# A change to a kernel

A Trainium2 kernel in Tile. Each change is traced through the code before it is run; then its result is given, and at the end why.

## The inputs

From the reference program:

~~~python
D_MODEL = 1024
BATCH = 1
SEQ = 512
DEPTH = 1
CTX_LEN = 256
GRID_W = 64
RET_W = D_MODEL // 2
RET_HEADS = 4
RET_HEAD_DIM = RET_W // RET_HEADS
FOURIER_W = D_MODEL - RET_W
FOURIER_GROUPS = 4
FOURIER_GROUP_DIM = FOURIER_W // FOURIER_GROUPS
MIX_W = RET_W + FOURIER_W
IN_W = 4 * RET_W + FOURIER_W
D_FF = ((8 * D_MODEL // 3 + 127) // 128) * 128
CONV_WIDTH = 3
CHUNK = 128
ROPE_BASE = 10000.0
NORM_EPS = 1e-6
N_MOD = 6
CONV_WIDTH_2 = D_MODEL // 2
CONV_KERNEL = 31
N_HEADS = 8
HEAD_DIM = 64
ATT_WIDTH = N_HEADS * HEAD_DIM
N_BRANCH = 2
D_FF_2 = -(-8 * D_MODEL // (3 * 256)) * 256
IN_COLS = 2 * CONV_WIDTH_2 + 3 * ATT_WIDTH + N_BRANCH * D_MODEL
Q_BLOCK = 128
EPS = 1e-6
_drawn_inputs = setup_inputs
def setup_inputs(seed=0):
    out = dict(first_inputs(seed))
    for name, value in second_inputs(seed + 1).items():
        if name != "x":
            out[name + "_2"] = value
    return out
def setup_inputs(seed=0):
    import zlib
    import numpy as np
    out = dict(_drawn_inputs(seed))
    spreads = {}
    factors = {'conv_b': 5.012,
     'pre_mix_g_2': 5.974,
     'post_mix_g_2': 6.766,
     'pre_ffn_g_2': 16.84,
     'post_ffn_g_2': 29.122,
     'conv_b_2': 8.0,
     'conv_ln_g_2': 29.369,
     'conv_ln_b_2': 28.141}
    for name, (base, spread) in spreads.items():
        noise = np.random.default_rng([zlib.crc32(name.encode()), seed]).standard_normal(out[name].shape)
        drawn = base * np.exp(spread * noise) if base else spread * noise
        out[name] = __import__('jax').numpy.asarray(drawn.astype(out[name].dtype))
    for name, factor in factors.items():
        out[name] = (out[name] * factor).astype(out[name].dtype)
    return out
~~~

## The kernel

This version passes the check below. Parts that the changes do not touch are left out, as marked.

~~~python
import math
import numpy as np
import concourse.bass as bass
import concourse.tile as tile
from concourse import mybir
F32 = mybir.dt.float32
F32R = mybir.dt.float32r
BF16 = mybir.dt.bfloat16
AF = mybir.ActivationFunctionType
ALU = mybir.AluOpType
AX = mybir.AxisListType
P = 128
SEQ, D, CTX = 512, 1024, 256
D_FF = 2816
CK = 31
# ... lines 16 to 22 stand in the diff
PRE = 0
SLOTS = {3: 2, 4: 2, 5: 2, 6: 2, 7: 2, 8: 2}
AH = (1, 0, 2)
FINE = 2
SEGS = (4, 4, 4, 4, 6)
AFTER = (1, 1, 1, 1, 5)
WAIT = (3, 3, 3, 3)
EXTRA = lambda full: {[n for n, e in enumerate(full) if e[3] == k][3] for k in ('out','wo')}
ADA_A, ADA_B = 6, 3
def constants():
    f = np.float32
    c = {}
    c["ident"] = np.eye(P, dtype=f)
    i = np.arange(P)
    lower = (i[:, None] >= i[None, :]).astype(f)
    c["tri"] = np.concatenate([-lower, lower], axis=1)
    m, q = i[:, None], i[None, :]
    c["dpos"] = np.concatenate(
        [np.maximum(q - m, 0), np.maximum(m - q, 0), np.broadcast_to(q + 1, (P, P)), np.broadcast_to(P - q, (P, P))],
        axis=1,
    ).astype(f)
    c["ppos"] = np.stack([127 - i, i, 255 - i, 127 - i, i, 128 + i, 0 * i + 128, 0 * i], axis=1).astype(f)
    t = np.arange(SEQ)
    freqs = (f(10000.0) ** (-np.arange(32, dtype=f) / f(32))).astype(f)
    ang = np.concatenate(
        [(t // 64).astype(f)[:, None] * freqs, (t % 64).astype(f)[:, None] * freqs], axis=1
    ).astype(f)
    cos, sin = np.cos(ang).astype(f), np.sin(ang).astype(f)
    c["rope"] = np.ascontiguousarray(np.concatenate([cos, sin], axis=1))
    tt = t.astype(np.int64)
    kc, ks = np.arange(257), np.arange(1, 256)
    angc = 2 * np.pi * ((tt[:, None] * kc[None]) % SEQ) / SEQ
    angs = 2 * np.pi * ((tt[:, None] * ks[None]) % SEQ) / SEQ
    c["dft_l"] = (np.concatenate([np.cos(angc), np.sin(angs)], axis=1) / np.sqrt(SEQ)).astype(f)
    ae = 2 * np.pi * ((i[:, None] * i[None]) % P) / P
    c["dft_d"] = (np.concatenate([np.cos(ae), np.sin(ae)], axis=1) / np.sqrt(P)).astype(f)
    return c
class Kernel:
    def __init__(self, nc, tc, d, sb, cpool, psp, dram):
# ... lines 62 to 69 stand in the diff
    def ps(self, shape=(P, 512)):
        return self.psp.tile(list(shape), F32, tag="ps", name=self.nm("ps"))
    def t2(self, shape=(P, 512), dt=F32):
        return self.sb.tile(list(shape), dt, tag="t2", bufs=8, name=self.nm("t2"))
    def s8(self, shape, dt=F32):
        return self.sb.tile(list(shape), dt, tag="s8", bufs=10, name=self.nm("s8"))
    def sm(self, shape, dt=F32):
        return self.sb.tile(list(shape), dt, tag="sm", bufs=8, name=self.nm("sm"))
# ... lines 78 to 81 left out
        return self.cp.tile(list(shape), dt, tag=n, name=n, bufs=1)
    def mm3(self, out, lh, ll, rh, rl, start, stop):
        mm = self.nc.tensor.matmul
        mm(out, lh, rh, start=start, stop=False)
        mm(out, ll, rh, start=False, stop=False)
        mm(out, lh, rl, start=False, stop=stop)
# ... lines 88 to 97 stand in the diff
        if wait == 0:
            self._advance(item)
        return item
    def _advance(self, item):
        while item[0] <= 0:
            if item[2]:
                with self.tc.high_priority(offset=item[2]):
                    w = next(item[1], None)
            else:
                w = next(item[1], None)
            if w is None:
                item[0] = None
                self.live.remove(item)
# ... lines 111 to 121 stand in the diff
                self._advance(item)
    def finish(self, *items):
        while any(i[0] is not None for i in items):
            self.tick()
    def flush_background(self):
        for steps in (self.bg, self.bg2):
            while steps:
                steps.pop(0)()
    def dense(self, out, parts):
        n, cost = len(parts), 0
        for i, (lh, ll, rh, rl) in enumerate(parts):
            self.mm3(out, lh, ll, rh, rl, i == 0, i == n - 1)
            cost += out.shape[-1]
            if cost >= 2048:
                cost = 0
                self.tick()
    def set_stream(self, order, ahead=2):
        self.order, self.ready, self.pos, self.done, self.ahead = order, {}, 0, 0, ahead
    def _emit(self, i):
        nc = self.nc
        kind, src, shape, extra = self.order[i]
        raw = self.sb.tile([P, 2048], F32, tag="raw", bufs=2, name=self.nm("raw"))
        rv = raw.rearrange("p (a b) -> p a b", a=shape[0])
        if kind == "w2":
            rv = raw.rearrange("p (a t b) -> p a t b", a=shape[0], t=2)
            for t in range(2):
                nc.sync.dma_start(out=rv[:, :, t, :], in_=src[t])
        else:
            nc.sync.dma_start(out=rv, in_=src)
        if kind == "ada":
            extra(raw)
            return
        if i in self.extra:
            hi, lo = self.s8([P, 2048], F32R), self.s8([P, 2048], F32R)
        else:
            hi = self.sb.tile([P, 2048], F32R, tag="wh", bufs=3, name=self.nm("wh"))
            lo = self.sb.tile([P, 2048], F32R, tag="wl", bufs=3, name=self.nm("wl"))
# ... lines 159 to 165 stand in the diff
            lo.rearrange("p (a b) -> p a b", a=a),
        )
    def chunk(self, key, ahead=None):
        while self.order[self.pos][0] == "ada":
            if self.done <= self.pos:
                self._emit(self.pos)
                self.done = self.pos + 1
            self.pos += 1
        i = self.pos
        assert self.order[i][3] == key, (self.order[i][3], key)
        self.pos += 1
        self.prefetch(self.ahead if ahead is None else ahead)
        return self.ready.pop(i)
    def prefetch(self, want):
        j = i = self.pos - 1
        while j < len(self.order):
# ... lines 182 to 185 left out
            if j >= self.done:
                self._emit(j)
                self.done = j + 1
            j += 1
    def ada_block(self, w, b, sv, col, kind, dst, mul_):
        nc = self.nc
        st = {}
        def step(raw, c):
            r = raw.rearrange("p (j f) -> p j f", j=2)
            if c == 0:
                st["acc"] = self.sb.tile([P, 1024], F32, tag="adaacc", bufs=1, name=self.nm("adaacc"))
                nc.gpsimd.memset(st["acc"], 0.0)
                nc.gpsimd.dma_start(out=st["acc"][0:1, :], in_=b[:, col : col + 1024])
                st["dst"] = dst()
                st["mul"] = mul_() if kind == "G" else None
                if kind == "G":
                    nc.gpsimd.dma_start(out=st["dst"], in_=st["mul"][0].partition_broadcast(P))
            acc = st["acc"]
            for jj in range(2):
                j = 2 * c + jj
                nc.vector.scalar_tensor_tensor(acc, r[:, jj], sv[:, j : j + 1], acc, op0=ALU.mult, op1=ALU.add)
            if c < 3:
                return
# ... lines 209 to 220 stand in the diff
                    nc.tensor.matmul(pg, self.ones, lo, start=False, stop=True)
# ... lines 222 to 238 stand in the diff
            for c in range(4)
        ]
    def square(self, src, ss, i, n):
        nc = self.nc
        junk = self.sb.tile([P, 512], BF16, tag="junk", bufs=1, name=self.nm("junk"))
        nc.scalar.activation(junk[:, : src.shape[-1]], src, AF.Square, accum_out=ss[:, 1 + i : 2 + i])
# ... lines 245 to 249 left out
    def power(self, ss):
        r = self.sm([P, 1])
        self.nc.gpsimd.tensor_tensor(r, ss[:, 0:1], self.mhalf, op=ALU.pow)
        return r
    def rstd(self, srcs, n):
        ss = self.sm([P, 4])
        for i, s in enumerate(srcs):
            self.square(s, ss, i, n)
        return self.power(ss)
    def post_norm(self, yG, ss, xt):
        r = self.power(ss)
        for hf in range(2):
            sl = slice(hf * 512, hf * 512 + 512)
            self.nc.vector.scalar_tensor_tensor(xt[:, sl], yG[hf], r, xt[:, sl], op0=ALU.mult, op1=ALU.add)
    def pre_norm(self, xt, tt, A, B, hh, hl, wait):
# ... lines 265 to 267 left out
        for hf in range(2):
            xn = self.t2()
            nc.vector.tensor_scalar(xn, xt[:, hf * 512 : hf * 512 + 512], r, None, op0=ALU.mult)
            xns.append(xn)
        yield wait
        for hf in range(2):
            xn = xns[hf]
            ps = self.ps()
            for q in range(4):
                nc.tensor.transpose(ps[:, q * P : q * P + P], xn[:, q * P : q * P + P], self.ident)
            h = xn
            for q in range(4):
                k = hf * 4 + q
                sl = slice(q * P, q * P + P)
                if hf == 0:
                    nc.scalar.activation(h[:, sl], ps[:, sl], AF.Identity, scale=A[:, k : k + 1], bias=B[:, k : k + 1])
                else:
                    nc.vector.tensor_scalar(
                        h[:, sl], ps[:, sl], A[:, k : k + 1], B[:, k : k + 1], op0=ALU.mult, op1=ALU.add
                    )
            hv = h.rearrange("p (k t) -> p k t", k=4)
            ks = slice(hf * 4, hf * 4 + 4)
            ts = slice(tt * P, tt * P + P)
            self.split(hv, hh[:, ks, ts], hl[:, ks, ts], eng="act")
    def load_x(self, src):
        self.x = [self.s8([P, 2, D]) for _ in range(2)]
        for i in range(2):
            self.nc.gpsimd.dma_start(
                out=self.x[i], in_=src[i * 256 : i * 256 + 256, :].rearrange("(t p) c -> p t c", p=P))
    def xt(self, tt):
        return self.x[tt // 2][:, tt % 2, :]
    def new_h(self):
        self.hh = self.sb.tile([P, 8, 512], F32R, tag="hh", bufs=1, name=self.nm("hh"))
        self.hl = self.sb.tile([P, 8, 512], F32R, tag="hl", bufs=1, name=self.nm("hl"))
    def columns(self, parts, eng):
        nc = self.nc
        n = sum(r for _, r, _ in parts)
        rows = self.t2([P, P])
        at = 0
        for name, r, src in parts:
            eng.dma_start(out=rows[at : at + r, :], in_=src)
            at += r
        yield 6
        ps = self.ps()
        nc.tensor.transpose(ps[:, :n], rows[:n, :], self.ident[:n, :n])
        t = self.const([P, n], name="cols")
        nc.vector.tensor_copy(t, ps[:, :n])
        at = 0
        for name, r, _ in parts:
            self.cols[name] = t[:, at : at + r]
            at += r
    def rows_of(self, name, lo=None, hi=None):
# ... lines 320 to 322 left out
        if lo is not None:
            ap = ap[:, lo:hi]
        return ap.rearrange("o (r p) -> (o r) p", p=P)
    def build(self):
        nc, d = self.nc, self.d
        self.cols = {}
        self.ident = self.const([P, P], name="ident")
        x0 = [self.s8([P, 2, D]) for _ in range(2)]
        xc = self.s8([P, 2, D])
# ... lines 332 to 336 left out
        self.onesf = self.const([P, P], name="onesf")
        nc.gpsimd.memset(self.onesf, 1.0)
        self.ones = self.const([P, P], F32R, name="ones")
        nc.gpsimd.tensor_copy(self.ones, self.onesf)
        g1 = self.spawn(self.columns(
# ... lines 342 to 347 left out
        def ada_load(k2):
            out = []
            for base in (1024, 0):
                if k2 % 2 == 0:
                    raw = self.s8([P, 8, 256])
                else:
                    raw = self.sb.tile([P, 8, 256], F32, tag="raw", bufs=2, name=self.nm("raw"))
# ... lines 355 to 358 left out
        def ada_mm(k2, raws):
            ps = self.ps()
            for n, raw in enumerate(raws):
# ... lines 362 to 366 left out
                hi = self.sb.tile([P, 8, 256], F32R, tag="wh", bufs=3, name=self.nm("wh"))
                lo = self.sb.tile([P, 8, 256], F32R, tag="wl", bufs=3, name=self.nm("wl"))
# ... lines 369 to 408 left out
        def norm_in(xt, tt, ctx):
            r = self.rstd([xt[:, 0:512], xt[:, 512:1024]], D)
            for hf in range(2):
# ... lines 412 to 416 left out
                pv = ps.rearrange("p (k t) -> p k t", k=4)
                ts = slice(tt * P, tt * P + P)
                dst = xnTc[:, hf * 4 : hf * 4 + 4, ts] if ctx else xnT[hf][:, :, ts]
# ... lines 420 to 423 left out
        for tt in range(2):
# ... lines 425 to 427 left out
        for tt in range(2, 4):
            norm_in(x0[tt // 2][:, tt % 2, :], tt, False)
        self.new_h()
        hh, hl = self.hh, self.hl
# ... lines 432 to 434 left out
        def modulate0(k, ctx):
            h = self.t2([P, 256 if ctx else 512])
            src = xnTc[:, k, :] if ctx else xnT[k // 4][:, k % 4, :]
# ... lines 438 to 443 left out
        def ada_tr(k2, pa):
# ... lines 445 to 452 left out
            ks = slice(2 * k2, 2 * k2 + 2)
            bb = cols["bada"][:, 8 + 2 * k2 : 10 + 2 * k2].unsqueeze(2).to_broadcast([P, 2, 2])
            nc.vector.tensor_tensor(A0[:, ks], m[:, 0:2], bb, op=ALU.add)
            gb = cols["g1"][:, ks].unsqueeze(2).to_broadcast([P, 2, 2])
            nc.vector.scalar_tensor_tensor(A0[:, ks], A0[:, ks], 1.0, gb, op0=ALU.add, op1=ALU.mult)
            bb = cols["bada"][:, ks].unsqueeze(2).to_broadcast([P, 2, 2])
            nc.vector.tensor_tensor(B0[:, ks], m[:, 2:4], bb, op=ALU.add)
        acc = [None] * 6
        wks = [wk, None]
        def keys(ks, which):
            for k in ks:
                if k == 4 and wks[1] is None:
                    wks[1] = self.chunk("k")
                wh, wl = wks[k // 4]
                for a in which:
                    if acc[a] is None:
                        acc[a] = self.ps()
                    ts = slice((a % 4) * P, (a % 4) * P + P)
                    lh, ll = (hh, hl) if a < 4 else (hch, hcl)
                    self.mm3(acc[a], lh[:, k, ts], ll[:, k, ts], wh[:, k % 4, :], wl[:, k % 4, :], k == 0, k == 7)
        LAT, CT = (0, 1, 2, 3), (4, 5)
        for k2 in range(4):
            ks = (2 * k2, 2 * k2 + 1)
            if k2 == 2:
                self.rows = self.s8([P, 2, 1024])
            pa = pas[k2] if k2 < len(pas) else ada_mm(k2, raws[k2])
            if k2 < 3 and len(raws) == k2 + 1:
                raws.append(ada_load(k2 + 1))
# ... lines 481 to 483 left out
            for k in ks:
# ... lines 485 to 491 left out
            for k in ks:
# ... lines 493 to 496 left out
        self.mixer1(hh, hl, hch, hcl, acc)
# ... lines 498 to 500 left out
    def late_columns(self):
        ro, g = self.rows_of, self.nc.gpsimd
        cwv = ro("conv_w")
        for parts in (
# ... lines 505 to 510 left out
        ):
            self.spawn(self.columns(parts, g))
    def make_stream(self):
        d, vec, cols = self.d, self.vec, self.cols
        def b512(w, k0, c0):
            return w.rearrange("(k p) f -> p k f", p=P)[:, k0 : k0 + 4, c0 : c0 + 512]
# ... lines 517 to 524 left out
        w_in2, w_o2 = d["w_in_2"][0], d["w_o_2"][0]
        wfi, wfo = d["w_ffn_in_2"][0], d["w_ffn_out_2"][0]
        order = []
        def add(kind, src, shape, key):
            order.append((kind, src, shape, key))
        for nm_, c0 in (("k", 512), ("v", 1024), ("f", 2048)):
            for c in range(2):
                add("w", b512(w_in, 4 * c, c0), (4, 512), nm_)
        add("w", d["dft_l"].rearrange("(k p) f -> p k f", p=P), (4, 512), "dft")
        for nm_, c0 in (("q", 0), ("g", 1536)):
            for c in range(2):
                add("w", b512(w_in, 4 * c, c0), (4, 512), nm_)
        for hf in range(2):
            for c in (1, 0):
                add("w", b512(w_out, 4 * c, hf * 512), (4, 512), "out")
        self.segs = []
        i = 0
        for n in SEGS:
            self.segs.append(list(range(i, i + n)))
            i += n
        def ffn_order(wu, wd):
            for s, seg in enumerate(self.segs):
                for j, t in enumerate(seg):
                    add("w2", apair(wu, t * P, D_FF + t * P), (8, 256), "up")
                    if s > 0 and j == self.down_after(s):
                        for t2_ in self.segs[s - 1][::2]:
                            add("w", b1024(wd, t2_), (2, 1024), "down")
            for t2_ in self.segs[-1][::2]:
                add("w", b1024(wd, t2_), (2, 1024), "down")
# ... lines 554 to 565 stand in the diff
                add("w", a256(w_in2, 3584 + j * 256), (8, 256), s_)
            elif s_[:2] == "yc":
                add("w", b512(d["w_conv_out_2"][0], 0, j * 512), (4, 512), s_)
            else:
                add("w", b512(d["w_att_out_2"][0], 0, j * 512), (4, 512), s_)
        for hf in range(2):
            for c in range(2):
                add("w", b512(w_o2, 4 * c, hf * 512), (4, 512), "wo")
# ... lines 574 to 582 left out
        ad += one(4096, "A", const(vec["Af"]), col("gf1")) + one(3072, "B", const(vec["Bf"]), None)
        ad += one(5120, "G", Gf, const(d["g_ffn_post"]))
        ad += two(1024, "A", const(vec["A1"]), col("g12")) + two(0, "B", const(vec["B1"]), None)
        ad += two(4096, "A", const(vec["A2"]), col("g22")) + two(3072, "B", const(vec["B2"]), None)
        ad += two(2048, "G", Ga, const(d["post_mix_g_2"]))
        last = two(5120, "G", Gf, const(d["post_ffn_g_2"]))
        ffn2 = [n for n, e in enumerate(order) if e[3] == "up"][22]
        keys_ = [e[3] for e in order]
        out0, up0, u0 = keys_.index("out"), keys_.index("up"), keys_.index("u")
        slots = dict(SLOTS)
        first, end = up0 + ADA_A, u0 - ADA_B
        for i in range(24):
# ... lines 595 to 601 stand in the diff
            full.append(e)
            for _ in range(slots.get(n, 0)):
                full.append(ad.pop(0))
        self.set_stream(full)
        self.extra = EXTRA(full)
        kk = [e[3] if e[0] != "ada" else None for e in full]
        n2 = [n for n, k in enumerate(kk) if k == "wo"][-1]
# ... lines 609 to 615 stand in the diff
    def mixer1(self, hh, hl, hch, hcl, acc):
        nc, d, cols = self.nc, self.d, self.cols
        dec = self.const([P, 8], name="dec")
        nc.gpsimd.dma_start(out=dec[:, 0:4], in_=d["ret_decay_fwd"][0].partition_broadcast(P))
        nc.gpsimd.dma_start(out=dec[:, 4:8], in_=d["ret_decay_bwd"][0].partition_broadcast(P))
        ppos = self.const([P, 8], name="ppos")
        nc.gpsimd.dma_start(out=ppos, in_=d["ppos"])
        tab = self.s8([P, 4, 512])
# ... lines 624 to 629 left out
        dpos = self.t2()
        nc.gpsimd.dma_start(out=dpos, in_=d["dpos"])
        dd = self.t2([P, 256])
        nc.gpsimd.dma_start(out=dd, in_=d["dft_d"])
        lg = self.const([P, 8], name="lg")
        t = self.sm([P, 8])
# ... lines 636 to 643 left out
        for i, (l, p) in enumerate(((lgf, 0), (lgb, 1), (lgf, 2), (lgf, 3), (lgb, 4), (lgb, 5), (lgf, 6), (lgb, 6))):
# ... lines 645 to 655 left out
        self.split(dd, ddh, ddl)
        hv = lambda ap: ap.rearrange("p (h c) -> p h c", h=4)
        def bc(ap, n):
            return ap.unsqueeze(2).to_broadcast([P, 4, n])
        def apply_rope(dst, ps, tt, scale):
            s = self.t2()
            nc.scalar.activation(s, ps, AF.Copy, scale=scale)
            v = s.rearrange("p (h s c) -> p h s c", h=4, s=2)
            cos = cosT[:, tt, :].unsqueeze(1).unsqueeze(1).to_broadcast([P, 4, 2, 64])
            sn = sinT[:, tt, :].unsqueeze(1).unsqueeze(1).to_broadcast([P, 4, 2, 64])
            m2 = self.t2()
            m2v = m2.rearrange("p (h s c) -> p h s c", h=4, s=2)
            nc.gpsimd.tensor_tensor(m2v, v[:, :, ::-1, :], sn, op=ALU.mult)
            nc.vector.tensor_tensor(dst.rearrange("p (h s c) -> p h s c", h=4, s=2), v, cos, op=ALU.mult)
            dv = dst.rearrange("p (h s c) -> p h s c", h=4, s=2)
            nc.vector.tensor_tensor(dv[:, :, 0], dv[:, :, 0], m2v[:, :, 0], op=ALU.subtract)
            nc.vector.tensor_tensor(dv[:, :, 1], dv[:, :, 1], m2v[:, :, 1], op=ALU.add)
        kk = self.s8([P, 4, 512])
        ckv = self.s8([P, 2, 2, 512])
        for a in range(2):
            nc.scalar.copy(ckv[:, a, 0, :], acc[4 + a])
        for a in range(4):
            apply_rope(kk[:, a, :], acc[a], a, 1.0)
        def proj(w, tt, lh=hh, ll=hl):
            ps = self.ps()
            ts = slice(tt * P, tt * P + P)
            self.dense(ps, [
                (lh[:, k, ts], ll[:, k, ts], w[k // 4][0][:, k % 4, :], w[k // 4][1][:, k % 4, :]) for k in range(8)])
            return ps
        vv = self.s8([P, 4, 512])
        w = [self.chunk("v") for _ in range(2)]
        for tt in range(2):
            nc.scalar.copy(ckv[:, tt, 1, :], proj(w, tt, hch, hcl))
        sf = self.const([P, 4, P], name="sf")
        def context():
            for dr in range(2):
                kws = []
                for a in range(2):
                    kw = self.t2()
                    nc.vector.tensor_tensor(hv(kw), hv(ckv[:, a, 0, :]), bc(wts[:, 2 + 2 * dr + a, :], P), op=ALU.mult)
                    kws.append(kw)
                yield 4
                ps = self.ps()
                for h in range(4):
                    hs = slice(h * P, h * P + P)
                    for a in range(2):
                        nc.tensor.matmul(ps[:, hs], kws[a][:, hs], ckv[:, a, 1, hs], start=(a == 0), stop=(a == 1))
                nc.scalar.copy(sf if dr == 0 else stb[:, 3], hv(ps))
        stb = self.s8([P, 4, 4, P])
        ctx = self.spawn(context())
        for tt in range(4):
            nc.scalar.copy(vv[:, tt, :], proj(w, tt))
        def state(dr, n):
            z = self.t2()
            nc.vector.tensor_tensor(hv(z), hv(kk[:, n, :]), bc(wts[:, dr, :], P), op=ALU.mult)
            yield 1
            ps = self.ps()
            for h in range(4):
                hs = slice(h * P, h * P + P)
                nc.tensor.matmul(ps[:, hs], z[:, hs], vv[:, n, hs], start=True, stop=True)
            yield ps
        def backward():
            for n in (3, 2, 1):
                s = state(1, n)
                yield next(s)
# ... lines 721 to 728 left out
        for tt in range(4):
# ... lines 730 to 759 left out
        def chunk(n):
# ... lines 761 to 771 left out
            st = state(0, n) if n < 3 else None
# ... lines 773 to 810 left out
            ts = slice(n * P, n * P + P)
# ... lines 812 to 814 left out
        for tt in range(4):
# ... lines 816 to 820 left out
        for tt in range(4):
# ... lines 822 to 826 left out
    def out_proj(self, key, mh, ml, order, G, A, B, needs=()):
# ... lines 828 to 831 left out
        w.append(self.chunk(key, ahead=0))
        self.h_ready = [None] * 4
        for group in ((0, 1), (2, 3)):
            for hf in range(2):
                for tt in group:
# ... lines 837 to 839 left out
                    ts = slice(tt * P, tt * P + P)
# ... lines 841 to 859 left out
    def up(self, ps, w, t, hh, hl, cs=slice(0, 512), nk=8):
        wh, wl = w
        fs = slice(t * P, t * P + P)
        self.dense(ps[:, cs], [(wh[:, k, fs], wl[:, k, fs], hh[:, k, cs], hl[:, k, cs]) for k in range(nk)])
# ... lines 864 to 875 left out
    def ffn(self, blk):
        nc, cols = self.nc, self.cols
        hh, hl = self.hh, self.hl
# ... lines 879 to 893 left out
        def act(pa, pb, t, gh, gl):
# ... lines 895 to 897 left out
            else:
                a, b = self.t2(), pb
                nc.scalar.activation(a, pa, AF.Silu)
            nc.vector.tensor_tensor(a, a, b, op=ALU.mult)
            self.split(a, gh, gl)
        def down(s, g):
            seg = self.segs[s]
            w = [self.chunk("down") for _ in seg[::2]]
# ... lines 906 to 908 left out
            for tt in range(4):
                ss, yG = self.ssb([P, 4]), []
                for hf in range(2):
                    ps = self.ps()
                    ts, cs = slice(tt * P, tt * P + P), slice(hf * 512, hf * 512 + 512)
                    self.dense(ps, [
                        (g[i][0][:, ts], g[i][1][:, ts], w[i // 2][0][:, i % 2, cs], w[i // 2][1][:, i % 2, cs])
                        for i in range(len(seg))])
                    yy = y[tt // 2][:, tt % 2, cs]
                    if s == 0:
                        nc.scalar.copy(yy, ps)
                    else:
                        nc.vector.tensor_tensor(yy, ps, yy, op=ALU.add)
                    if last:
                        self.square(yy, ss, hf, D)
                        yG.append(self.t2())
                        (nc.vector if tt == 3 else nc.gpsimd).tensor_tensor(yG[hf], yy, G[:, cs], op=ALU.mult)
                if last:
# ... lines 927 to 929 left out
                    if blk == 1:
                        nc.scalar.dma_start(out=self.xs[tt * P : tt * P + P, :], in_=xt)
                        self.h_ready.append(self.spawn(
                            self.pre_norm(xt, tt, self.vec["A1"], self.vec["B1"], self.hh, self.hl, WAIT[tt]), urgent=URGENT))
# ... lines 934 to 936 left out
        for s, seg in enumerate(self.segs):
            gh, gl = self.s8([P, 4, 512], F32R), self.s8([P, 4, 512], F32R)
            g = [(gh[:, i, :], gl[:, i, :]) for i in range(4)]
            if len(seg) > 4:
                gm = self.s8([P, 4, 512], F32R)
                g += [(gm[:, i, :], gm[:, 2 + i, :]) for i in range(2)]
            if s == 0:
                self.up_first("up", lambda i, pa, pb: act(pa, pb, seg[i], *g[i]))
            for j in range(2 if s == 0 else 0, len(seg)):
                w = self.chunk("up")
                pa, pb = self.ps(), self.ps()
                self.up(pa, w, 0, hh, hl)
                self.up(pb, w, 1, hh, hl)
# ... lines 950 to 957 left out
    def mixer2(self):
        nc, d, cols = self.nc, self.d, self.cols
        hh, hl = self.hh, self.hl
        u = self.s8([P, 4, 512])
        ca = self.s8([P, 4, 512])
        half = self.sb.tile([P, 1024], F32, tag="adaacc", bufs=1, name=self.nm("taps"))
        def conv_steps(j):
            cw = lambda k: cols["cw2"][:, k * 4 + j : k * 4 + j + 1]
            def first():
                if j == 3:
                    nc.scalar.activation(
                        ca[:, j, :], u[:, j, :], AF.Identity, scale=cw(CK - 1), bias=cols["cb2"][:, j : j + 1])
                    return
                nc.vector.tensor_scalar(
                    ca[:, j, :], u[:, j, :], cw(CK - 1), cols["cb2"][:, j : j + 1], op0=ALU.mult, op1=ALU.add)
            def tap(sh):
                w = cw(CK - 1 - sh)
                if j == 3:
                    m = half[:, sh % 2 * 512 : sh % 2 * 512 + SEQ - sh]
                    nc.scalar.activation(m, u[:, j, : SEQ - sh], AF.Identity, scale=w)
                    nc.gpsimd.tensor_tensor(ca[:, j, sh:], ca[:, j, sh:], m, op=ALU.add)
                    return
                nc.vector.scalar_tensor_tensor(
                    ca[:, j, sh:], u[:, j, : SEQ - sh], w, ca[:, j, sh:], op0=ALU.mult, op1=ALU.add)
            return [first] + [(lambda sh=sh: tap(sh)) for sh in range(1, CK)]
        last = {}
        def ev_u(j, pv, pg):
            s = self.t2()
            last["sig"] = nc.scalar.activation(s, pg, AF.Sigmoid)
            nc.vector.tensor_tensor(u[:, j, :], pv, s, op=ALU.mult)
            if j < 3:
                self.bg += conv_steps(j)
            else:
                self.bg2 = conv_steps(j)
        self.rate = RATE
        self.up_first("u", ev_u)
        for j in range(2, 4):
            w = self.chunk("u")
            pv, pg = self.ps(), self.ps()
# ... lines 997 to 1010 stand in the diff
        nc.vector.tensor_copy(tri, nt)
        ntri, msk = tri[:, 0], tri[:, 1]
        nbig = self.const([P, P], F32R, name="nbig")
        nc.vector.tensor_scalar(nbig, self.ident, -1e30, None, op0=ALU.mult)
        nones = self.const([P, P], F32R, name="nones")
        nc.vector.tensor_scalar(nones, self.onesf, -1.0, None, op0=ALU.mult)
# ... lines 1017 to 1022 stand in the diff
                ps = self.ps()
                self.up(ps, w, t, hh, hl)
                nc.scalar.activation(dst[:, j, :], ps, AF.Copy, scale=sc)
        def gcs(j):
            if j % 2 == 0:
                gc[j // 2] = self.s8([P, 4, 512])
            w = self.chunk(f"gc{j}")
            for t in range(2):
                ps = self.ps()
                self.up(ps, w, t, hh, hl)
                n = 2 * j + t
                nc.vector.tensor_copy(gc[n // 4][:, n % 4, :], ps)
# ... lines 1035 to 1037 left out
        def head(h):
            j, b = h // 2, slice(64 * (h % 2), 64 * (h % 2) + 64)
            zs = [self.ps(), self.ps(), self.ps()]
            for i in (1, 3, 2, 0):
                u_, c0, c1 = AT[i]
                mm(zs[u_][:, c0:c1], kT[b, j, i * P : i * P + P], qT[b, j, i * P : 512], start=i < 3)
                mm(zs[u_][:, c0 : c0 + P], nbig, msk, start=False)
            L = [None] * 3
            for u_ in (1, 2, 0):
                n = WD[u_]
                t = self.t2()
                act(t[:, :n], zs[u_][:, :n], AF.Abs)
                act(t[:, :n], t[:, :n], AF.Exp, scale=-1.0)
                act(t[:, :n], t[:, :n], AF.Ln, bias=1.0)
                nc.vector.scalar_tensor_tensor(t[:, :n], zs[u_][:, :n], 0.0, t[:, :n], op0=ALU.max, op1=ALU.add)
                lh, ll = self.t2(dt=F32R), self.t2(dt=F32R)
                self.split(t[:, :n], lh[:, :n], ll[:, :n], eng="dve")
                L[u_] = (lh, ll)
            yield 3
            for i in (3, 2, 1, 0):
                u_, c0, c1 = AT[i]
                for i2 in range(3, i - 1, -1):
                    u2, d0, d1 = AT[i2]
                    for pc in L[u2]:
                        mm(zs[u_][:, c1 - (d1 - d0) : c1], ntri if i2 == i else nones, pc[:, d0:d1], start=False)
            a = [None] * 3
            for u_ in (2, 1, 0):
                n = WD[u_]
                t = self.t2()
                act(t[:, :n], zs[u_][:, :n], AF.Exp)
                ah, al = self.t2(dt=F32R), self.t2(dt=F32R)
                self.split(t[:, :n], ah[:, :n], al[:, :n])
                a[u_] = (ah, al)
            yield 2
            ps = self.ps()
            vs = slice(j * P, j * P + P)
            for i in range(4):
                u_, c0, c1 = AT[i]
                self.mm3(ps[:, i * P : 512], vh[:, i, vs], vl[:, i, vs], a[u_][0][:, c0:c1], a[u_][1][:, c0:c1],
                         i == 0, i == 3)
            self.split(ps[b, :], oTh[b, j, :], oTl[b, j, :])
        with self.tc.issue_after(last["sig"].ins):
            table = nc.scalar.preload_act_table_set("natural_log_exp_and_others")
# ... lines 1081 to 1111 stand in the diff
            for j in range(4):
# ... lines 1113 to 1122 stand in the diff
                tv, pv.rearrange("p (k c) -> p k c", k=4), self.ident.unsqueeze(1).to_broadcast([P, 4, P]), op=ALU.mult)
            v = self.sm([P, 8])
# ... lines 1125 to 1131 stand in the diff
                    pr[:, k * P : k * P + P], v[:, 4 + k : 5 + k].to_broadcast([P, P]), self.ident, start=True, stop=True)
# ... lines 1133 to 1144 stand in the diff
            with self.tc.issue_after(last["exp"].ins):
                last["silu"] = nc.scalar.activation(
# ... lines 1147 to 1156 stand in the diff
            for t in range(2):
                ps = self.ps()
                self.up(ps, w, t, hh, hl)
                s = self.t2()
                with self.tc.issue_after(last["silu"].ins):
                    nc.scalar.activation(s, ps, AF.Sigmoid)
# ... lines 1163 to 1168 stand in the diff
                self.up(ps, w, q, oTh, oTl, nk=4)
                s = sg[t]
# ... lines 1171 to 1177 stand in the diff
                ps = self.ps()
# ... lines 1179 to 1186 stand in the diff
        self.load_x(self.xs)
        merge(1, w, 3, gates(3))
        self.out_proj("wo", mh, ml, (0, 1), self.rows[:, 0, :], self.vec["A2"], self.vec["B2"])
def tile_kernel(nc, tc, d):
    with (
        tc.tile_pool(name="cst", bufs=1) as cst,
        tc.tile_pool(name="sb", bufs=1) as sb,
# ... lines 1194 to 1204 left out
def kernel(**inputs):
# ... lines 1206 to 1210 left out
    for name, a in named:
        arrays[f"in_{name}"] = a
        d[name] = nc.dram_tensor(f"in_{name}", a.shape, mybir.dt.from_np(a.dtype), kind="ExternalInput").ap()
    d["out"] = nc.dram_tensor("out_0", _OUT[0], mybir.dt.from_np(np.dtype(_OUT[1])), kind="ExternalOutput").ap()
# ... lines 1215 to 1218 left out
~~~

## The check

Each version is built for the chip and then run in the instruction-level simulator with its race detector on. The run must end, and the outputs must be finite and agree with the reference within bounds. A version can fail by a data race, a semaphore race, a deadlock, NaN or inf, wrong values, a read of memory that it has not written, or a refusal by the build. The simulator fills memory that was never written with NaN and refuses most reads of bytes that still belong to an earlier tile. Tile gives a tile its slot at its first write; tiles of one tag take their slots in the order in which the code first writes them, while other ready work may be reordered; a deadlock over slots is found when the kernel is built.

## Change 1, to the kernel above

~~~diff
--- before.py
+++ after.py
@@ -16,7 +16,14 @@
 EPS = 1e-6
 RS = 128.0 ** -0.5
 URGENT = 400
-RATE = 3
+RATE = 1
+RA, RB = (8,0,2), (5,1,5)
+LNW = 0
+LNP = 4
+LN1, LN2, LN3 = 1, 2, 2
+HU, LU = 0, 0
+ATT = 'qk0 v2 qk1 gc0 qk2 gc1 qk3 gc2 gc3 ga0 ga1'
+HEADS = {'qk0': 0, 'v2': 1, 'qk1': 2, 'gc0': 3, 'qk2': 4, 'gc1': 5, 'qk3': 6, 'gc2': 7}
 SMALL = 'sync'
 SMALL2 = 'gpsimd'
 DORD = 'v x0 x1 X1 a0 k c'.split()
@@ -62,8 +69,8 @@
         self.nc, self.tc, self.d = nc, tc, d
         self.sb, self.cp, self.psp, self.dram = sb, cpool, psp, dram
         self.n = 0
-        self.bg, self.bg2, self.rate = [], [], 0
-        self.live = []
+        self.bg, self.bg2, self.rate, self.credit = [], [], 0, 0
+        self.live, self.blocks = [], 0
     def nm(self, s):
         self.n += 1
         return f"{s}_{self.n}"
@@ -88,10 +95,10 @@
     def split(self, src, hi, lo, eng="act"):
         nc = self.nc
         if eng == "act":
-            nc.scalar.copy(hi, src)
+            a = nc.scalar.copy(hi, src)
         else:
-            nc.vector.tensor_copy(hi, src)
-        nc.vector.tensor_tensor(lo, src, hi.bitcast(F32), op=ALU.subtract)
+            a = nc.vector.tensor_copy(hi, src)
+        return a, nc.vector.tensor_tensor(lo, src, hi.bitcast(F32), op=ALU.subtract)
     def spawn(self, gen, wait=0, urgent=0):
         item = [wait, gen, urgent]
         self.live.append(item)
@@ -111,11 +118,13 @@
                 return
             item[0] += w
     def tick(self):
-        for _ in range(self.rate):
-            if self.bg:
-                self.bg.pop(0)()
-        if self.bg2:
-            self.bg2.pop(0)()
+        self.credit += self.rate
+        n, self.credit = int(self.credit), self.credit % 1
+        for steps, n, at in ((self.bg, n, 1), (self.bg2, self.rate and 1, 0)):
+            for step in steps[:n]:
+                with self.tc.issue_after(self.anchor[at].ins):
+                    step()
+            del steps[:n]
         for item in list(self.live):
             if item[0] is not None:
                 item[0] -= 1
@@ -159,7 +168,7 @@
         pieces = FINE if i in self.fine else 1
         for n in range(pieces):
             sl = slice(n * 2048 // pieces, (n + 1) * 2048 // pieces)
-            self.split(raw[:, sl], hi[:, sl], lo[:, sl])
+            self.anchor = self.split(raw[:, sl], hi[:, sl], lo[:, sl])
         a = shape[0]
         self.ready[i] = (
             hi.rearrange("p (a b) -> p a b", a=a),
@@ -209,12 +218,20 @@
             self.spawn(reduce(acc))
         def reduce(acc):
             dst = st["dst"]
-            yield 8
-            mul = mul_() if kind == "A" else None
+            parts = []
+            self.blocks += 1
+            early = self.blocks <= 3
+            R0, R1, R2 = RA if early else RB
+            yield R0
             for hf in range(2):
-                hi, lo = self.t2(dt=F32R), self.t2(dt=F32R)
-                self.split(acc[:, hf * 512 : hf * 512 + 512], hi, lo)
-                yield 2
+                if hf == 0 or not R1:
+                    for h2 in range(2) if R1 else (hf,):
+                        hi, lo = self.t2(dt=F32R), self.t2(dt=F32R)
+                        self.split(acc[:, h2 * 512 : h2 * 512 + 512], hi, lo)
+                        parts.append((hi, lo))
+                    yield R2
+                mul = mul_() if kind == "A" else None
+                hi, lo = parts[hf]
                 if kind == "G":
                     pg = self.ps()
                     nc.tensor.matmul(pg, self.ones, hi, start=True, stop=False)
@@ -222,17 +239,32 @@
                     sl = slice(hf * 512, hf * 512 + 512)
                     nc.vector.tensor_tensor(dst[:, sl], pg, dst[:, sl], op=ALU.mult)
                     continue
-                ps = self.ps()
-                for q in range(4):
-                    o = ps[:, 2 * q : 2 * q + 2]
-                    nc.tensor.matmul(o, hi[:, q * P : q * P + P], self.ones[:, 0:2], start=True, stop=False)
-                    nc.tensor.matmul(o, lo[:, q * P : q * P + P], self.ones[:, 0:2], start=False, stop=True)
+                if early:
+                    ps = self.ps()
+                    for q in range(4):
+                        o = ps[:, 2 * q : 2 * q + 2]
+                        nc.tensor.matmul(o, hi[:, q * P : q * P + P], self.ones[:, 0:2], start=True, stop=False)
+                        nc.tensor.matmul(o, lo[:, q * P : q * P + P], self.ones[:, 0:2], start=False, stop=True)
+                    ks = slice(hf * 4, hf * 4 + 4)
+                    if kind == "A":
+                        nc.vector.scalar_tensor_tensor(
+                            dst[:, ks], ps[:, 0:8:2], 1.0, mul[:, ks], op0=ALU.add, op1=ALU.mult)
+                    else:
+                        nc.vector.tensor_copy(dst[:, ks], ps[:, 0:8:2])
+                    continue
+                ps, t, m = self.ps(), self.t2(), self.sm([P, 4])
+                nc.tensor.matmul(ps, self.ones, hi, start=True, stop=False)
+                nc.tensor.matmul(ps, self.ones, lo, start=False, stop=True)
+                tv = t.rearrange("p (k c) -> p k c", k=4)
+                nc.vector.tensor_tensor(
+                    tv, ps.rearrange("p (k c) -> p k c", k=4), self.ident.unsqueeze(1).to_broadcast([P, 4, P]),
+                    op=ALU.mult)
                 ks = slice(hf * 4, hf * 4 + 4)
                 if kind == "A":
-                    nc.vector.scalar_tensor_tensor(
-                        dst[:, ks], ps[:, 0:8:2], 1.0, mul[:, ks], op0=ALU.add, op1=ALU.mult)
+                    nc.vector.tensor_reduce(m, tv, axis=AX.X, op=ALU.add)
+                    nc.vector.scalar_tensor_tensor(dst[:, ks], m, 1.0, mul[:, ks], op0=ALU.add, op1=ALU.mult)
                 else:
-                    nc.vector.tensor_copy(dst[:, ks], ps[:, 0:8:2])
+                    nc.vector.tensor_reduce(dst[:, ks], tv, axis=AX.X, op=ALU.add)
         wv = w.rearrange("(p j) c -> p j c", j=8)
         return [
             ("ada", wv[:, 2 * c : 2 * c + 2, col : col + 1024], (2, 1024), (lambda raw, c=c: step(raw, c)))
@@ -554,12 +586,13 @@
         ffn_order(w_up, w_down)
         for j in range(4):
             add("w2", apair(w_in2, j * P, 512 + j * P), (8, 256), "u")
-        for c in range(2):
-            add("w", b512(w_in2, 4 * c, 2048), (4, 512), "v2")
         for s_ in self.ORDER2:
-            j = int(s_[2])
+            j = int(s_[-1])
             if s_[:2] == "qk":
                 add("w2", apair(w_in2, 1024 + j * P, 1536 + j * P), (8, 256), s_)
+            elif s_ == "v2":
+                for c in range(2):
+                    add("w", b512(w_in2, 4 * c, 2048), (4, 512), s_)
             elif s_[:2] == "gc":
                 add("w", a256(w_in2, 2560 + j * 256), (8, 256), s_)
             elif s_[:2] == "ga":
@@ -595,7 +628,7 @@
             n = first + i * (end - first) // 24
             slots[n] = slots.get(n, 0) + 1
         for i in range(4):
-            slots[ffn2 + i] = 1
+            slots[ffn2 + 10 + i] = 1
         ad += last
         full = []
         for n, e in enumerate(order):
@@ -609,7 +642,7 @@
         self.fine = set()
         for st in (kk.index("up"), kk.index("u"), n2 + 1):
             self.fine |= set(range(st, st + 3))
-    ORDER2 = ["qk0", "gc0", "qk1", "gc1", "qk2", "gc2", "qk3", "gc3", "ga0", "yc0", "yc1", "ya0", "ga1", "ga2", "ya1", "ga3"]
+    ORDER2 = (ATT + " yc0 yc1 ya0 ga2 ya1 ga3").split()
     @staticmethod
     def down_after(s):
         return AFTER[s]
@@ -997,14 +1030,6 @@
             self.up(pv, w, 0, hh, hl)
             self.up(pg, w, 1, hh, hl)
             ev_u(j, pv, pg)
-        vh, vl = self.s8([P, 4, 512], F32R), self.s8([P, 4, 512], F32R)
-        w = [self.chunk("v2") for _ in range(2)]
-        for tt in range(4):
-            ps = self.ps()
-            ts = slice(tt * P, tt * P + P)
-            self.dense(ps, [
-                (hh[:, k, ts], hl[:, k, ts], w[k // 4][0][:, k % 4, :], w[k // 4][1][:, k % 4, :]) for k in range(8)])
-            self.split(ps, vh[:, tt, :], vl[:, tt, :])
         nt = self.t2([P, 2, P])
         nc.gpsimd.dma_start(out=nt, in_=d["tri"].rearrange("p (a c) -> p a c", a=2))
         tri = self.const([P, 2, P], F32R, name="tri")
@@ -1017,6 +1042,15 @@
         qT, kT = self.s8([P, 4, 512]), self.s8([P, 4, 512])
         oTh, oTl = self.s8([P, 4, 512], F32R), self.s8([P, 4, 512], F32R)
         gc = [None, None]
+        vh, vl = self.s8([P, 4, 512], F32R), self.s8([P, 4, 512], F32R)
+        def values():
+            w = [self.chunk("v2") for _ in range(2)]
+            for tt in range(4):
+                ps = self.ps()
+                ts = slice(tt * P, tt * P + P)
+                self.dense(ps, [
+                    (hh[:, k, ts], hl[:, k, ts], w[k // 4][0][:, k % 4, :], w[k // 4][1][:, k % 4, :]) for k in range(8)])
+                self.split(ps, vh[:, tt, :], vl[:, tt, :])
         def qk(j):
             w = self.chunk(f"qk{j}")
             for t, dst, sc in ((0, qT, 0.125), (1, kT, 1.0)):
@@ -1081,31 +1115,27 @@
         def act(*a, **k):
             with self.tc.issue_after(table.ins):
                 last["exp"] = nc.scalar.activation(*a, **k)
-        qk(0)
-        hd = [self.spawn(head(0))]
-        gcs(0)
-        hd.append(self.spawn(head(1)))
-        qk(1)
-        self.finish(*hd[:1])
-        hd.append(self.spawn(head(2)))
-        gcs(1)
-        self.finish(*hd[:2])
-        hd.append(self.spawn(head(3)))
-        qk(2)
-        self.finish(*hd[:3])
-        hd.append(self.spawn(head(4)))
-        gcs(2)
-        self.finish(*hd[:4])
-        hd.append(self.spawn(head(5)))
-        qk(3)
-        self.finish(*hd[:5])
-        hd.append(self.spawn(head(6)))
-        gcs(3)
-        self.flush_background()
+        gs = []
+        def gas(j):
+            if j == 0:
+                self.flush_background()
+                ln.append(self.spawn(norm(), wait=LNW, urgent=LU))
+                gs.append(self.s8([P, 4, 512]))
+            w = self.chunk(f"ga{j}")
+            for t in range(2):
+                ps = self.ps()
+                self.up(ps, w, t, hh, hl)
+                nc.scalar.copy(gs[0][:, 2 * j + t, :], ps)
         def norm():
+            def total(t, parts):
+                for n, p in enumerate(parts):
+                    eng = nc.gpsimd if n < len(parts) - LNP else nc.vector
+                    eng.tensor_tensor(t, *((p, parts[n + 1]) if n == 0 else (t, p)), op=ALU.add) if n != 1 else None
+            tm = self.t2()
+            total(tm, [ca[:, j, :] for j in range(4)])
+            yield LN1
             pm = self.ps()
-            for j in range(4):
-                nc.tensor.matmul(pm, self.onesf, ca[:, j, :], start=(j == 0), stop=(j == 3))
+            nc.tensor.matmul(pm, self.onesf, tm, start=True, stop=True)
             for j in range(4):
                 nc.vector.scalar_tensor_tensor(ca[:, j, :], pm, -1.0 / 512, ca[:, j, :], op0=ALU.mult, op1=ALU.add)
             sqs = []
@@ -1113,10 +1143,10 @@
                 sq = self.t2()
                 nc.scalar.activation(sq, ca[:, j, :], AF.Square)
                 sqs.append(sq)
-            yield 1
+            total(sqs[0], sqs)
+            yield LN2
             pv = self.ps()
-            for j in range(4):
-                nc.tensor.matmul(pv, self.onesf, sqs[j], start=(j == 0), stop=(j == 3))
+            nc.tensor.matmul(pv, self.onesf, sqs[0], start=True, stop=True)
             t = self.t2()
             tv = t.rearrange("p (k c) -> p k c", k=4)
             nc.vector.tensor_tensor(
@@ -1125,7 +1155,7 @@
             nc.vector.tensor_reduce(v[:, 0:4], tv, axis=AX.X, op=ALU.add)
             nc.vector.tensor_scalar(v[:, 0:4], v[:, 0:4], 1.0 / 512, EPS, op0=ALU.mult, op1=ALU.add)
             nc.gpsimd.tensor_tensor(v[:, 4:8], v[:, 0:4], self.mhalf.to_broadcast([P, 4]), op=ALU.pow)
-            yield 1
+            yield LN3
             pr = self.ps()
             for k in range(4):
                 nc.tensor.matmul(
@@ -1133,12 +1163,18 @@
             for j in range(4):
                 nc.vector.tensor_tensor(ca[:, j, :], ca[:, j, :], pr, op=ALU.mult)
             yield 0
-        ln = self.spawn(norm())
-        self.finish(*hd)
-        hd.append(self.spawn(head(7)))
-        self.finish(ln)
+        ln, hd = [], []
+        for st in ATT.split():
+            if st == "v2":
+                values()
+            else:
+                {"qk": qk, "gc": gcs, "ga": gas}[st[:2]](int(st[2]))
+            h = HEADS.get(st)
+            if h is not None:
+                self.finish(*hd[: max(h - 1, 0)])
+                hd.append(self.spawn(head(h), urgent=HU))
+        self.finish(*hd, *ln)
         self.rate = 0
-        self.finish(*hd)
         uh, ul = self.s8([P, 4, 512], F32R), self.s8([P, 4, 512], F32R)
         for j in range(4):
             s = self.t2()
@@ -1147,10 +1183,9 @@
                     s, ca[:, j, :], AF.Silu, scale=cols["lng"][:, j : j + 1], bias=cols["lnb"][:, j : j + 1])
             self.split(s, uh[:, j, :], ul[:, j, :])
         with self.tc.issue_after(last["silu"].ins):
-            for g in gc:
+            for g in gc + gs:
                 nc.scalar.activation(g, g, AF.Sigmoid)
-        mh = [self.s8([P, 4, 512], F32R) for _ in range(2)]
-        ml = [self.s8([P, 4, 512], F32R) for _ in range(2)]
+        mh, ml = [None] * 2, [None] * 2
         def gates(j):
             w = self.chunk(f"ga{j}")
             out = []
@@ -1163,6 +1198,8 @@
                 out.append(s)
             return out
         def merge(c, w, j, sg):
+            if j % 2 == 0:
+                mh[c], ml[c] = self.s8([P, 4, 512], F32R), self.s8([P, 4, 512], F32R)
             for t in range(2):
                 q = 2 * (j % 2) + t
                 ps = self.ps()
@@ -1171,7 +1208,6 @@
                 nc.vector.tensor_tensor(s, ps, s, op=ALU.mult)
                 nc.vector.tensor_tensor(s, s, gc[c][:, q, :], op=ALU.add)
                 self.split(s, mh[c][:, q, :], ml[c][:, q, :])
-        sg = gates(0)
         for c in range(2):
             w = self.chunk(f"yc{c}")
             for q in range(4):
@@ -1179,8 +1215,8 @@
                 self.up(ps, w, q, uh, ul, nk=4)
                 nc.vector.tensor_tensor(gc[c][:, q, :], ps, gc[c][:, q, :], op=ALU.mult)
         w = self.chunk("ya0")
-        merge(0, w, 0, sg)
-        merge(0, w, 1, gates(1))
+        for j in range(2):
+            merge(0, w, j, [gs[0][:, 2 * j + t, :] for t in range(2)])
         sg = gates(2)
         w = self.chunk("ya1")
         merge(1, w, 2, sg)
~~~

### Trace

1. The hunks in order.
 - Constants: `RATE` goes from 3 to 1. `RA`/`RB`, the `LN*` values, `ATT` and `HEADS` are new.
 - `__init__`: adds `credit` and `blocks`.
 - `split`: returns its two instructions.
 - `tick`: pops background steps by credit, each under `issue_after(self.anchor[at].ins)`.
 - `_emit`: stores `self.anchor`.
 - `reduce`: new waits, and for later blocks a ones-matmul followed by an identity mask and a `tensor_reduce` (tags `ps`, `t2`, `sm`).
 - `make_stream`: `v2` moves into `ORDER2`, and the last ada slots move by 10.
 - `mixer2`: the `vh`/`vl` block becomes `values()`, `gas` and `gs` appear, `norm` sums on elementwise engines first, a loop over `ATT` drives everything, and `mh`/`ml` are allocated later (tag `s8`).

2. `tick` and `split`. `self.anchor` is a pair (hi copy, lo subtract). Index 1 is always a Vector instruction and serves `bg`. Index 0 is Scalar, because `_emit` calls `split` with the default `eng="act"`, and serves `bg2`. Is the anchor set before the first pop? Both lists are filled only in `ev_u`, long after many `_emit` calls, so yes. With rate 1, credit becomes 1, `n` is 1 and the remainder is 0. One `bg` step and one `bg2` step go out per tick. At rate 0 both slices are empty.

3. Stream order. `ORDER2` reads qk0, v2, qk1, gc0, qk2, gc1, qk3, gc2, gc3, ga0, ga1, yc0, yc1, ya0, ga2, ya1, ga3. The consumer loop takes qk0, then two `v2` chunks, and so on through ga1. After it come yc0, yc1, ya0, `gates(2)`, ya1 and `gates(3)`. `int(s_[-1])` on `v2` gives 2, which is unused. The assert on `key` holds throughout.

4. `reduce`. For `RA=(8,0,2)`, R1 is 0, so each half splits and yields 2, and `parts[hf]` exists. For `RB=(5,1,5)`, both halves split at hf 0 and then one yield follows. The wide matmul writes [P,512] F32, one 2 KiB bank. Both matmuls cover the same columns, the first with `start=True`. Every row of `ps` is the column sum of the split, and the identity mask followed by the X reduction picks element c on partition c, the same value as the narrow form. The Vector product takes one PSUM input and one SBUF input, within the single-PSUM-input limit that the Trainium skill's "PSUM — Partial Sum Buffer" gives. No fault shows here.

5. Slots of `s8` (10) in `mixer2`. `rows`, `u`, `ca`, `qT`, `kT`, `vh`, `vl`, `oTh`, `oTl` and `gc[0]` make ten. `gc[1]` is the eleventh, first written in gc2. Does `u` free in time? `bg` holds 3 × 31 = 93 steps. Ticks known before gc2: u chunks 2 and 3 give 8, qk0 4, v2 8, and qk1, gc0, qk2, gc1, qk3 give 20, a total of 40. About 50 steps that read `u` are therefore written after `gc[1]`'s first write.

6. Is that a deadlock? The remaining steps before the flush are anchored on chunks no later than ga1, emitted by the gc3 call with two ahead. That emission needs the third-last `wh` slot, which gc2's matmuls free; those matmuls need only `ps`, not `gc[1]`. The steps run by `flush_background` carry no anchor at all. So these steps can be ready while the `gc[1]` copy waits, and ready work may be reordered. The printed lines show no cycle, though the `ps` count is left out. `gs[0]` is the twelfth tile; its first copy follows the last head's third stage in code order, so `qT`, `kT`, `vh` and `vl` can free for it.

7. `values()` against the heads. The loop is `for st in ATT.split():` with `HEADS = {'qk0': 0, 'v2': 1, ...`. The first trip runs `qk(0)`, then `hd.append(self.spawn(head(h), urgent=HU))` with h = 0. The second trip runs `values()`. Thus head 0 is spawned before any write of `vh`, whereas the removed block wrote all four rows of `vh` and `vl` before `qk(0)`. Can head 0 reach its read of `vh` before `values()` has finished?

8. Head 0's counter by hand. `spawn` has wait 0, so `_advance` runs the first stage at once; `yield 3` sets the counter to 3. Each tick does `item[0] -= 1` and then `_advance`. Tick 3 brings it to 0 and runs the second stage; `yield 2` sets 2. Tick 5 brings it to 0 and runs the third stage.

9. Ticks in `values()` by hand. `dense` adds `out.shape[-1]` = 512 per part and ticks at 2048, which is after parts 4 and 8. Each `tt` has eight parts, so two ticks.
 - tt = 0: ticks 1 and 2, then the split writes `vh[:, 0, :]`, `vl[:, 0, :]`.
 - tt = 1: ticks 3 and 4, then row 1 is written.
 - tt = 2: tick 5 falls after the fourth part, before this trip's split.
 - tt = 3: ticks 7 and 8, then row 3 is written.
 The two `self.chunk("v2")` calls contain no tick.

10. At tick 5 head 0's third stage runs `for i in range(4):` with `self.mm3(ps[:, i * P : 512], vh[:, i, vs], vl[:, i, vs], ...`. For i = 0 and 1 the rows are written. For i = 2 and 3, `vh[:, 2, 0:128]` and `vh[:, 3, 0:128]`, and the same of `vl`, have no earlier writer in the code. Could dependency tracking put the later splits first? Tile traces accesses in code order, so the writes of rows 2 and 3 are later writes that must wait for these reads. Nothing makes the read wait for them. `finish(*hd[:max(h-1,0)])` does not hold head 0 back either; it only drives heads onward.

11. What do those bytes hold? The tiles have their slots from the row 0 writes, in a tag whose slots earlier tiles used. Rows 2 and 3 are bytes this tile has not written, so the simulator refuses the matmul's read as memory never written or still another tile's. Head 1 is spawned after `values()` and is sound, as are later heads.

12. The remaining places. In `norm`, `total` skips n = 1: n = 0 adds parts 0 and 1, then 2 and 3 are added. With `LNP=4` all go to Vector; `total(sqs[0], sqs)` works in place at identical addresses. The ones-matmul over the summed tile gives the same sum. `gas` appends `gs` before its copies, and `flush_background` precedes `norm`'s reads of `ca`. `mh[0]` is set at j = 0 and `mh[1]` at j = 2, before use.

13. Weighing. The slot pressure of step 5 shows no printed cycle. The early read of steps 8 to 10 follows from fixed counts in the generated code: five ticks of delay against eight ticks of `values()`. It is certain on every schedule. The forecast is a refused read of unwritten parts of `vh` by head 0.

Verdict before the run: it reads memory that it has not written, or goes out of bounds (chance of passing: 4 in 100).

### Result

The version read memory that it had not written, or went out of bounds.

~~~text
RuntimeError: Attempt to read data for sbuf tensor s8_868_5486 (id: 630) accessed memory that's potentially conflicting with
  - s8_673_4125 (line 82, 
~~~

## Trying a fix

Steps 7 to 11 found it: s8_868_5486 is likely vh or vl, read by head 0 at tick 5; the missing rows still belong to s8_673_4125, whose entry is cut after line 82. Head 0 must start four ticks later, so its third stage follows the eight ticks of values().

~~~diff
--- before.py
+++ after.py
@@ -1173,5 +1173,5 @@
             if h is not None:
                 self.finish(*hd[: max(h - 1, 0)])
-                hd.append(self.spawn(head(h), urgent=HU))
+                hd.append(self.spawn(head(h), wait=0 if h else 4, urgent=HU))
         self.finish(*hd, *ln)
         self.rate = 0
~~~

Head 0's stages now run at ticks 4, 7 and 9, and values() writes its last row after tick 8. Head 1 starts between ticks 8 and 9, the same overlap that later heads have, so ps and t2 demand should match theirs. The slot order for gc[1] against the readers of u got through the build of the failing version; the main risk left is that the later start of head 0 changes the slot order, and left-out ps counts add a smaller one. Chance of passing: 84 in 100.

The patched version passed the check.

The run confirms that the patched version passes in the build and simulator; it was not run on a chip. The patch cures the fault through a fixed count and gives up head 0's overlap with the first four ticks of `values()`. "Head 0 must start four ticks later" is too strong: delaying only its third stage would also put the reads after the writes. Four is the smallest start wait that works, since three puts that stage at tick 8, before the last split.

## Why change 1 failed

The deciding rule has two parts. The check refuses most reads of bytes that still belong to an earlier tile, this matmul's among them, and dependencies follow code order, so a write emitted later waits for the read instead of feeding it. In the passing kernel all of `vh` and `vl` was written before `qk(0)`, so before head 0 existed. On a chip the matmuls would multiply stale bytes, so harm follows from the code; not run.

The trace in hindsight. The forecast was right. Steps 8 to 10 decided it, and their recount agrees. The slot question of steps 5 and 6, which leaned on a `ps` count left out, is settled for the build and simulator: the patched version keeps the same tiles and anchors and ends. The sums and the `gs`, `flush_background` and `mh` order of step 12 and the wide reduction of step 4 also stand in that version.

To carry over. When a producer block is moved behind the spawn of a tick-driven generator that reads its tile, count the ticks inside the producer against the generator's start wait and yields, and check that each write whose bytes a stage reads is emitted before that stage.
